# A change to a kernel

A Trainium2 kernel in Tile. Each change is traced through the code before it is run; then its result is given, and at the end why.

## The inputs

From the reference program:

~~~python
D_MODEL = 1024
BATCH = 1
SEQ = 512
DEPTH = 1
N_META = 16
BLOCK = 128
MLA_HEADS = 8
QK_NOPE = 64
QK_ROPE = 32
V_HEAD = 64
Q_LORA = 256
KV_LORA = 128
ROPE_THETA = 10000.0
MLA_WIDTH = MLA_HEADS * V_HEAD
CONV_CH = 512
CONV_K = 31
CONV_WIDTH = CONV_CH
MIX_WIDTH = MLA_WIDTH + CONV_WIDTH
IN_COLS = 2 * CONV_CH + Q_LORA + KV_LORA + QK_ROPE
N_KEYS = 128
N_EXPERTS = N_KEYS * N_KEYS
PEER_HEADS = 8
PEER_DK = 128
PEER_DK_HALF = PEER_DK // 2
PEER_TOPK = 16
PEER_CHUNK = 128
NORM_EPS = 1e-6
DEPTH_2 = 2
N_A_LAYERS = DEPTH_2 // 2
N_B_LAYERS = DEPTH_2 - N_A_LAYERS
CONV_WIDTH_2 = 3
FFN_HIDDEN = -(-8 * D_MODEL // (3 * 256)) * 256
N_HEADS = 16
N_KV_GROUPS = 4
HEADS_PER_GROUP = N_HEADS // N_KV_GROUPS
HEAD_DIM = 64
L_CMP = 32
D_CMP = 16
L_SLC = 64
N_SEL = 16
WINDOW = 512
CMP_HIDDEN = 256
Q_BLOCK = 64
N_KV_SETS = 6
RMS_EPS = 1e-5
NEG_INF = -1e30
FORCE_BONUS = 1e4
_drawn_inputs = setup_inputs
def setup_inputs(seed=0):
    out = dict(first_inputs(seed))
    for name, value in second_inputs(seed + 1).items():
        if name != "x":
            out[name + "_2"] = value
    return out
def setup_inputs(seed=0):
    import zlib
    import numpy as np
    out = dict(_drawn_inputs(seed))
    spreads = {}
    factors = {'g_q': 3.397,
     'b_conv_ln': 3.054,
     'g_out_attn': 3.25,
     'g_out_conv': 3.24,
     'g_ffn_norm': 7.147,
     'kv_norm_2': 8.0,
     'cmp_pe_k_2': 22.827,
     'cmp_pe_v_2': 60.604,
     'b_norm_2': 8.0,
     'f_norm_2': 3.506}
    for name, (base, spread) in spreads.items():
        noise = np.random.default_rng([zlib.crc32(name.encode()), seed]).standard_normal(out[name].shape)
        drawn = base * np.exp(spread * noise) if base else spread * noise
        out[name] = __import__('jax').numpy.asarray(drawn.astype(out[name].dtype))
    for name, factor in factors.items():
        out[name] = (out[name] * factor).astype(out[name].dtype)
    return out
~~~

## The kernel

This version passes the check below. Parts that the changes do not touch are left out, as marked.

~~~python
import math
from contextlib import ExitStack
import numpy as np
import concourse.bass as bass
import concourse.tile as tile
from concourse import mybir
F32 = mybir.dt.float32
F32R = mybir.dt.float32r
F16 = mybir.dt.float16
U32 = mybir.dt.uint32
AF = mybir.ActivationFunctionType
OP = mybir.AluOpType
AX = mybir.AxisListType
PSUM = bass.MemoryType.PSUM
D = 1024
T = 512
M0 = 16
TP = T + M0
HF = TP // 2
# ... lines 20 to 23 left out
def _cols_layout():
    pos = 0
    for name, n in (("g_mix", 8), ("g_ffn", 8), ("g_final", 8), ("a_norm", 8), ("kv_norm", 8), ("b_norm", 8),
                    ("f_norm0", 8), ("f_norm1", 8), ("final_norm", 8), ("g_q", 2), ("g_kv", 1), ("conv_b", 4),
                    ("g_ln", 4), ("b_ln", 4), ("g_oa", 4), ("g_oc", 4), ("conv_w", 124), ("a_conv", 24)):
        COLS[name] = (pos, n)
        pos += n
    return -(-(pos + 8) // 16) * 16 - 8
NCOL = _cols_layout()
# ... lines 33 to 39 stand in the diff
CN = 1
N0 = 20
N1 = 24
N2 = 31
N3 = 0
NDB = 1
# ... lines 46 to 52 stand in the diff
GB = 3
GU = 1
FE = (5, 10)
QG = 1
DC = ()
# ... lines 58 to 60 left out
GP_ = 2
# ... lines 62 to 73 left out
EP = (2, 3)
NN = ((0, 1), (2, 3), ())
NSAP = (("s", 1, 3), ("m", 1, 3), ("o", 1, 2))
HF_ = (5, 7)
HU = (0, 3)
# ... lines 79 to 85 stand in the diff
        self.pieces, self.la_load, self.la_split = pieces, la_load, la_split
        self.pos = self.nload = self.nsplit = 0
        self.r, self.hl, self.width = {}, {}, width
        self.on_pool = set()
    def pump(self, load_to, split_to):
# ... lines 91 to 98 left out
        while self.nsplit < min(split_to + 1, len(self.pieces)):
# ... lines 100 to 102 left out
            nc.scalar.copy(hi[:, :n], t[:, :n])
# ... lines 104 to 115 left out
    V, S, PE, GP = nc.vector, nc.scalar, nc.tensor, nc.gpsimd
# ... lines 117 to 120 left out
def _body(tc, nc, V, S, PE, GP, A, out, upto, tap, ctx):
    def pool(stack, name, bufs=1, **kw):
        if kw.get("space") != bass.MemoryType.DRAM:
# ... lines 124 to 128 left out
    xp = pool(ctx, "xp")
# ... lines 130 to 137 left out
    def psum_set(kind):
# ... lines 139 to 141 left out
        for tag, banks, bufs in PSUM_SETS[kind]:
            psums[tag] = (pool(pstack[0], f"ps_{kind}_{tag}", bufs, space=PSUM), banks)
    def bank(tag="m"):
        p, n = psums[tag]
        return p.tile([128, 512 * n], F32, name=tag)
    psum_set("gemm")
    pieces = []
    for f in range(6):
        pieces.append(A["w_in"][f])
    for p in (A["w_in"][6], A["w_uq"][0], A["w_in"][7], A["w_uq"][1], A["w_in"][8], A["w_in"][9], A["w_ukv"]):
        pieces.append(p)
    for f in range(10, 12):
        pieces.append(A["w_in"][f])
    on_pool = set()
    for d in range(8):
        if d in PW:
            on_pool.add(len(pieces))
        pieces.append(A["w_out"][d])
    for f in range(8):
        pieces.append(A["wq"][f])
    ahead = [c for c in range(128) if c % 8 < AHEAD + (c >= 128 - 8 * EXTRA)]
    runs = []
    for b in range(0, 128, RUN):
# ... lines 165 to 167 left out
        runs.append((fr[:m], sp_, fr[m:]))
    fresh = [c for f0, _, f1 in runs for c in f0 + f1]
    for n, c in enumerate(ahead + fresh):
        if n >= len(ahead) + PF or n < len(ahead) and n % 6 in PA:
            on_pool.add(len(pieces))
        pieces.append(A["u"][c])
    for f in range(24):
        pieces.append(A["a_w_in"][f])
    for d in range(8):
        pieces.append(A["a_w_out"][d])
    def ffn_pieces(i):
        for f in range(2 * NF):
            pieces.append(A["w_gu"][i, f])
        for d in range(8):
            for a, b in ((0, 8), (8, 16), (16, 22)):
                pieces.append(A["w_down"][i, d][:, a * 128:b * 128])
    ffn_pieces(0)
    for f in range(8):
        pieces.append(A["w_kv"][f])
    for q in range(4):
        pieces.append(A["w_kvv"][q])
    for f in (8, *range(8)):
        pieces.append(A["w_qg"][f])
    for d in range(8):
        pieces.append(A["w_o"][d])
# ... lines 193 to 203 left out
    ident = cst.tile([128, 128], F32, name="ident")
    nc.scalar.dma_start(ident, A["ident"])
# ... lines 206 to 209 left out
    def col(name, i=0):
        p, n = COLS[name]
        return cols[:, p + i:p + i + 1]
    def r32(ap):
        return ap.bitcast(F32)
    def split(hi, lo, src, g):
        if g is None:
            S.copy(hi, src)
            V.tensor_tensor(lo, src, r32(hi), op=OP.subtract)
        else:
            S.activation(hi, src, AF.Copy, scale=g)
            V.scalar_tensor_tensor(lo, src, g, r32(hi), op0=OP.mult, op1=OP.subtract)
    def mm3(ps, w, wc, xh, xl, first, last):
        wh, wl = w[0][:, wc:wc + 128], w[1][:, wc:wc + 128]
        PE.matmul(ps, lhsT=wh, rhs=xh, start=first, stop=False)
        PE.matmul(ps, lhsT=wh, rhs=xl, start=False, stop=False)
        PE.matmul(ps, lhsT=wl, rhs=xh, start=False, stop=last)
# ... lines 227 to 235 left out
        ps = bank()
# ... lines 237 to 243 left out
    class Norm:
# ... lines 245 to 247 left out
        def add(self, src, g=1.0, eng=None):
# ... lines 249 to 255 left out
        def blocks(self):
            return [(i, slice(i * 128, min(i * 128 + 128, self.n)), min(128, self.n - i * 128))
                    for i in range(-(-self.n // 128))]
        def rows_mm(self, ps=None):
            self.ps = bank() if ps is None else ps
            for i, sl, m in self.blocks():
                PE.matmul(self.ps[:m, i:i + 1], lhsT=self.acc[:, sl], rhs=ones[:, 0:1], start=True, stop=True)
        def rows_fin(self, dim, e):
# ... lines 264 to 266 left out
            parts = [(128, slice(0, 4))] + [(m, slice(i, i + 1)) for i, sl, m in self.blocks() if m < 128]
            for m, c in parts:
                S.activation(sd[:m, c], self.ps[:m, c], AF.Sqrt, bias=eps[:m, e:e + 1], scale=1.0 / dim)
            for m, c in parts:
                V.reciprocal(r[:m, c], sd[:m, c])
            return r
        def spread(self, r, name="rq", ps=None, own=None):
            ps = bank() if ps is None else ps
            dg = sm.tile([128, TP], F32, name="sq")
            for i, sl, m in self.blocks():
                V.tensor_scalar(dg[:m, sl], ident[:m, :m], r[:m, i:i + 1], None, op0=OP.mult)
            rb = (own or sm).tile([128, TP], F32, name=name, bufs=1)
            PE.matmul(ps[:, :T], lhsT=ones, rhs=dg[:, :T], start=True, stop=True)
            S.copy(rb[:, :T], ps[:, :T])
            if self.n > T:
# ... lines 282 to 284 left out
                S.copy(rb[:, T:], ps[:, :m])
# ... lines 286 to 289 left out
        def finish(self, dim, e, name="rB", own=None):
            return self.spread(self.rows(dim, e), name, own=own)
    def xtile(p, h="xh", l="xl", n=8, c=T, bufs=None):
        return p.tile([128, n, c], F32R, name=h, bufs=bufs), p.tile([128, n, c], F32R, name=l, bufs=bufs)
# ... lines 294 to 304 left out
    with ExitStack() as st:
        b1 = pool(st, "b1")
        wk = pool(st, "wk", 2)
# ... lines 308 to 314 left out
        vt.append(vm)
# ... lines 316 to 319 left out
        xh, xl = xtile(xp, c=TP)
        nrm = Norm(TP)
        ws.pump(0, 0)
        for k in range(8):
            split(xh[:, k], xl[:, k], hT[:, k], col("g_mix", k))
# ... lines 325 to 327 left out
        def gemm_tp(w, kc, x_h, x_l, c0=0, ps=None, ks=None):
            if ps is None:
                ps = bank("d")
            for k in ks or range(kc):
                wh, wl = (w[i][:, c0 + k * 128:c0 + k * 128 + 128] for i in range(2))
                for a in range(2):
                    o = ps[:, a * 512:a * 512 + HF]
                    sl = slice(a * HF, (a + 1) * HF)
                    PE.matmul(o, lhsT=wh, rhs=x_h[:, k, sl], start=k == 0, stop=False)
                    PE.matmul(o, lhsT=wh, rhs=x_l[:, k, sl], start=False, stop=False)
                    PE.matmul(o, lhsT=wl, rhs=x_h[:, k, sl], start=False, stop=k == kc - 1)
            return ps
        def glu_b(pb):
            tb = wk.tile([128, TP], F32, name="tb")
            V.tensor_tensor(h2(tb), halves(pb), h2(rB), op=OP.mult)
# ... lines 343 to 345 left out
        def glu_a(j, sg, pa):
            ta = wk.tile([128, TP], F32, name="tb")
            V.scalar_tensor_tensor(h2(ta), halves(pa), 0.5, h2(rB), op0=OP.mult, op1=OP.mult)
            V.scalar_tensor_tensor(cb[:, j, 14:], sg, 1.0, ta, op0=OP.add, op1=OP.mult)
        def conv_d(j, lo, hi):
            for i in range(lo, hi):
                w = col("conv_w", 31 * j + i)
                if i == lo and (lo == 0 or j in CB):
                    V.tensor_scalar(cacc[j], cb[:, j, i:i + T], w, col("conv_b", j), op0=OP.mult, op1=OP.add)
# ... lines 355 to 357 left out
        def conv_a(j, n):
            both = j in CB
            acc = wk.tile([128, T], F32, name="cva", bufs=1) if both else cacc[j]
            for i in range(n):
                w = col("conv_w", 31 * j + i)
                if i == 0:
                    S.activation(acc, cb[:, j, 0:T], AF.Identity, scale=w, bias=0.0 if both else col("conv_b", j))
# ... lines 365 to 372 left out
            if both:
                dq.append(join())
            elif n < 31:
                dq.append(conv_d(j, n, 31))
        def start_conv(j, n):
            if n:
                aq.append(conv_a(j, n))
            if j in CB or not n:
                dq.append(conv_d(j, n, 31))
# ... lines 382 to 401 left out
        def conv_norm():
# ... lines 403 to 430 left out
            for j in range(4):
                S.activation(cacc[j], cacc[j], AF.Silu, bias=col("b_ln", j), scale=col("g_ln", j))
                split(xmh[:, j], xml[:, j], cacc[j], col("g_oc", j))
# ... lines 434 to 437 left out
            rc.append(nl)
# ... lines 439 to 445 left out
        rB = nrm.finish(D, 0)
        cq = wka.tile([128, 2, T], F32, name="cq")
        nq = Norm(T)
        for j in range(2):
# ... lines 450 to 457 left out
            V.tensor_tensor(cq[:, j], ps, rB[:, M0:], op=OP.mult)
            nq.add(cq[:, j])
        ps = gemm_tp(get(), 8, xh, xl)
        nq.rows_mm()
        ckv = wka.tile([128, TP], F32, name="ckv")
        V.tensor_tensor(h2(ckv), halves(ps), h2(rB), op=OP.mult)
# ... lines 464 to 466 left out
        ps = gemm_tp(get(), 8, xh, xl)
        rq = nq.spread(rq)
        rkv = nkv.finish(128, 0, "rkv", wka)
        cqh, cql = xtile(wka, "cqh", "cql", 2)
        for j in range(2):
            V.scalar_tensor_tensor(cq[:, j], cq[:, j], col("g_q", j), rq, op0=OP.mult, op1=OP.mult)
            split(cqh[:, j], cql[:, j], cq[:, j], None)
        krf = wk.tile([64, TP], F32, name="tb")
        V.tensor_tensor(h2(krf), halves(ps)[:64], h2(rB)[:64], op=OP.mult)
        pb = gemm_tp(get(), 8, xh, xl)
        V.scalar_tensor_tensor(ckv, ckv, col("g_kv"), rkv, op0=OP.mult, op1=OP.mult)
        kvh, kvl = xtile(wka, "kvh", "kvl", 1, TP)
        split(kvh[:, 0], kvl[:, 0], ckv, None)
# ... lines 480 to 483 left out
        V.tensor_tensor(kr1, kr1, kr2, op=OP.add)
        sg = glu_b(pb)
        for a in range(0, 8, 2):
            V.tensor_copy(kh[64:96, a:a + 2], kr1[:, None].to_broadcast([32, 2, TP]))
# ... lines 488 to 512 left out
        for c in range(4):
            ps = gemm_tp(w, 1, kvh, kvl, c * 128)
            S.copy(h2(kh[0:64, 2 * c]), halves(ps)[0:64])
            V.tensor_copy(h2(kh[0:64, 2 * c + 1]), halves(ps)[64:128])
        for b in range(4):
            ps = bank()
            sl = slice(b * 128, b * 128 + 128)
            PE.matmul(ps, lhsT=kvh[:, 0, sl], rhs=w[0][:, 512:], start=True, stop=False)
            PE.matmul(ps, lhsT=kvh[:, 0, sl], rhs=w[1][:, 512:], start=False, stop=False)
            PE.matmul(ps, lhsT=kvl[:, 0, sl], rhs=w[0][:, 512:], start=False, stop=True)
            (V.tensor_copy if b % 2 else S.copy)(vt[b], ps)
        ps = bank()
        PE.matmul(ps[:M0], lhsT=ckv[:, T:], rhs=w[2][:, 512:], start=True, stop=True)
        S.copy(vm, ps[:M0])
# ... lines 527 to 531 left out
        PO = [sum(NK[:i]) for i in range(4)]
        QT = [512, 512, 384, 256, 128]
        TO = [sum(QT[:j]) for j in range(5)]
        Pb = [wkb.tile([128, sum(NK)], F32, name=f"P{z}") for z in range(3)]
        Tb = [wkb.tile([128, sum(QT)], F32, name=f"PT{z}") for z in range(2)]
# ... lines 537 to 560 left out
        def at_s(h):
            P = Pb[h % 3]
# ... lines 563 to 566 left out
            for i in range(4):
                q = qh(h)[:96, i * 128:(i + 1) * 128]
                L = M0 + 128 * (i + 1)
                if i < 3:
                    PE.matmul(views[i], lhsT=q, rhs=kh[:, h, :L], start=True, stop=True)
# ... lines 572 to 575 left out
            for i in range(4):
                L = M0 + 128 * (i + 1)
                x = P[:, PO[i]:PO[i] + L]
                m0 = sm4[:, 0, i:i + 1]
                if i < 3:
                    V.tensor_tensor_reduce(x, in0=views[i], in1=tri[:, TP - L:], scale=1.0, scalar=3.0e38,
                                           op0=OP.add, op1=OP.min, accum_out=m0)
                else:
                    V.tensor_tensor_reduce(x[:, :M0], in0=sA[:, 416:432], in1=tri[:, :M0], scale=1.0, scalar=3.0e38,
                                           op0=OP.add, op1=OP.min, accum_out=m0)
                    V.tensor_tensor_reduce(x[:, M0:], in0=sD, in1=tri[:, M0:], scale=1.0, scalar=m0,
                                           op0=OP.add, op1=OP.min, accum_out=m0)
                S.activation(x, x, AF.Exp, bias=sm4[:, 0, i:i + 1], scale=-1.0, accum_out=sm4[:, 1, i:i + 1])
                yield
        def at_n(h, ii):
            P, sm4 = Pb[h % 3], sms[h]
            if 0 in ii:
                V.reciprocal(sm4[:, 2], sm4[:, 1])
            for i in ii:
                x = P[:, PO[i]:PO[i] + M0 + 128 * (i + 1)]
                V.tensor_scalar(x, x, sm4[:, 2, i:i + 1], None, op0=OP.mult)
        def at_t(h, b):
            P, PT = Pb[h % 3], Tb[h % 4]
# ... lines 599 to 601 left out
            for j in blocks:
                n = 128 if j < 4 else M0
                for i in range(max(j - 1, 0), 4):
                    PE.transpose(pt[:n, c:c + 128], P[:, PO[i] + 128 * j:PO[i] + 128 * j + n], ident)
                    c += 128
            n = QT[blocks[0]]
            (V.tensor_copy if b in MC else S.copy)(PT[:, TO[b]:TO[b] + n], pt[:, :n])
            if b == 3:
                S.copy(PT[:M0, TO[4]:TO[4] + 128], pt[:M0, n:n + 128])
        def at_o(h, js):
# ... lines 612 to 619 left out
            if js[-1] == 4:
                na.add(ob[c])
                z = zt(c, F32R)
                XM.append((z[:, 0], z[:, 1]))
                split(*XM[c], ob[c], col("g_oa", c))
        more, done = rest(), None
        for k in range(12):
            if k == 2:
                done = next(more, 1)
                psum_set("mlb")
                xc.append(xp.tile([128, 2, 4, T], F32R, name="xh"))
                tx = xp.tile([128, 2, sum(QT)], F32, name="xl")
# ... lines 632 to 634 left out
            for b in range(4):
# ... lines 636 to 648 left out
                if done == 1 and not (aq or dq):
                    cq_.append(conv_norm())
# ... lines 651 to 653 left out
        if done == 1:
            tick(100, 100)
            cq_.append(conv_norm())
# ... lines 657 to 667 left out
    H = [hT[:, k, M0:] for k in range(8)]
    def dump():
        for k in range(8):
            nc.sync.dma_start(out[k * 128:(k + 1) * 128, :], H[k])
    if upto <= 0:
        return dump()
    with ExitStack() as st:
        with st0 as st1:
            with ExitStack() as st2:
                xq = pool(st2, "xq")
                kbd = xq.tile([128, 8, 256], F32, name="kbd")
                nc.gpsimd.dma_start(kbd, A["keys"])
                xgh, xgl = xtile(xq, "xgh", "xgl")
                def product(X, n, rname, step, evac, il, ir):
                    todo, rb, pss = [], None, {}
                    def part(d, ks):
# ... lines 684 to 687 left out
                        for k in ks:
                            mm3(pss[d], pss["w"], (d % 2) * 512 + k * 128, *X[k], k == 0, k == 3)
                    def done(e):
                        step()
                        t = xq.tile([128, T], F32, name="tn", bufs=2)
                        V.tensor_tensor(t, pss[e], rb, op=OP.mult)
                        V.tensor_tensor(H[e], t, H[e], op=OP.add)
# ... lines 695 to 711 left out
                product(XM, na, "rB", cstep, lambda d: None, *IL[0])
# ... lines 713 to 715 left out
                def low(d):
                    V.scalar_tensor_tensor(xgl[:, d], H[d], col("g_ffn", d), r32(xgh[:, d]), op0=OP.mult, op1=OP.subtract)
                def enter_p(d):
                    S.activation(xgh[:, d], H[d], AF.Copy, scale=col("g_ffn", d))
                    if d:
                        low(d - 1)
                    nrm.add(H[d], eng=GP if d < P2 else V)
                    if d == 7:
                        low(7)
# ... lines 725 to 733 stand in the diff
                r4 = rB = None
                prev = None
                sS = []
                def scores(h, qT):
                    if h == 0:
# ... lines 739 to 742 left out
                        PE.matmul(ps[:, i * 256:(i + 1) * 256], lhsT=qT[:, i * 128:(i + 1) * 128],
                                  rhs=kbd[:, h], start=True, stop=True)
                    for i in range(4):
                        S.activation(sS[2 * i + h // 4][:, h % 4].rearrange("p a n -> p (a n)"), ps[:, i * 256:(i + 1) * 256],
                                     AF.Copy, scale=r4[:, i:i + 1])
# ... lines 748 to 757 stand in the diff
                    qT = xq.tile([128, T], F32, name="qT", bufs=2)
                    S.copy(qT, ps)
                    if h == 0:
                        r4 = nrm.rows(D, 0)
                    elif h == 1:
                        rB = nrm.spread(r4, "rB")
                    if prev is not None:
                        scores(*prev)
                    prev = (h, qT)
                    for k in ((), (0, 1))[h] if h < 2 else (h,):
                        norm_x(k)
                scores(*prev)
                dup = gx.tile([128, len(GROUPS), 128], F32, name="dup")
                xt = []
# ... lines 772 to 778 stand in the diff
                    S.copy(xt[a], ps)
            ig = pool(st1, "ig")
            wk = pool(st1, "wk2", 2)
            iop = ig.tile([128, 128, 2], F16, name="iop")
            nc.gpsimd.dma_start(iop, A["iop"])
            dr = pool(ctx, "dr", 1, space=bass.MemoryType.DRAM)
            gd = dr.tile([NSB, 128, 128, SUB], F32, name="gd")
            ad = {c: dr.tile([128, TD], F32, name=f"ad{c}") for c in ahead}
            def u_chunk(c, p, bufs=3):
                w = ws.get()
                ps = bank()[:, :TD]
                mm_late(ps, w, 0, [xnh[:, k, :TD] for k in range(8)], [xnl[:, k, :TD] for k in range(8)])
# ... lines 791 to 815 stand in the diff
                yield
                for n, (a, v, j) in enumerate(todo):
                    if n + GB - 1 < len(todo):
                        load(*todo[n + GB - 1])
# ... lines 820 to 847 stand in the diff
                    if gat and next(gat[0], 1):
                        gat.pop(0)
            def top16(chains):
                for dv, di, src, tmp in chains:
                    V.max(dv[:, 0:8], src)
# ... lines 853 to 861 left out
            def rank(i, heads):
                if 0 in heads:
                    rk[i] = (wk.tile([128, 8, 2, 16], F32, name="sv", bufs=1),
                             wk.tile([128, 8, 2, 16], U32, name="si", bufs=1),
                             wk.tile([128, 8, 16], F32, name="ts", bufs=1),
                             wk.tile([128, 8, 16], U32, name="tp", bufs=1))
                sv, si, ts, tp = rk[i]
                for h in heads:
                    ch = []
                    for u in range(4):
                        tmp = wk.tile([128, 128], F32, name="tmp", bufs=4)
                        ch.append((sv[:, h + u // 2, u % 2], si[:, h + u // 2, u % 2],
# ... lines 874 to 879 left out
                    for u in range(2):
                        c = wk.tile([128, 112], F32, name="cand", bufs=2)
                        s0, s1 = sv[:, h + u, 0], sv[:, h + u, 1]
                        V.tensor_tensor(c[:, 0:64].rearrange("p (a b) -> p a b", a=4),
                                        s0[:, 0:4, None].to_broadcast([128, 4, 16]),
                                        s1[:, None, :].to_broadcast([128, 4, 16]), op=OP.add)
                        V.tensor_tensor(c[:, 64:112].rearrange("p (a b) -> p a b", a=12),
                                        s0[:, 4:16, None].to_broadcast([128, 12, 4]),
                                        s1[:, None, 0:4].to_broadcast([128, 12, 4]), op=OP.add)
                        tmp = wk.tile([128, 128], F32, name="tmp", bufs=4)
                        ch.append((ts[:, h + u], tp[:, h + u], c, tmp[:, :112]))
                    top16(ch)
                    yield 3.0
            def decode(i):
                sv, si, ts, tp = rk.pop(i)
                tpf = tp.rearrange("p h k -> p (h k)")
                ii = wk.tile([128, 8, 128], U32, name="ol")[:, :4]
# ... lines 897 to 906 left out
                V.tensor_tensor(fl[:, 2:4], fl[:, 2:4], fl[:, 4, None].to_broadcast([128, 2, 128]), op=OP.mult)
# ... lines 908 to 910 left out
                V.tensor_tensor(ge, ts, ts[:, :, 0:1].to_broadcast([128, 8, 16]), op=OP.subtract)
                yield 2.2
                S.activation(ge, ge, AF.Exp)
                for p in range(2):
                    sif = wk.tile([128, 16, 8, 2], F16, name="sif", bufs=1)
                    S.copy(sif, si[:, :, p].rearrange("p h a -> p a h")[:, :, :, None]
                           .to_broadcast([128, 16, 8, 2]))
                    eq = wk.tile([128, 16, 128], F16, name="o0", bufs=1)
                    V.tensor_tensor(eq.rearrange("p a (n t) -> p a n t", t=2),
                                    fl[:, p].rearrange("p (n t) -> p n t", t=2)[:, None]
                                    .to_broadcast([128, 16, 64, 2]),
                                    iop[:, 0:16, None, :].to_broadcast([128, 16, 64, 2]), op=OP.is_equal)
                    yield 1.3
                    e = eq.rearrange("p a (h k t) -> p (a h) k t", h=8, t=2)
                    V.tensor_tensor(e, e, sif.rearrange("p a h t -> p (a h) t")[:, :, None, :]
                                    .to_broadcast([128, 128, 8, 2]), op=OP.mult)
# ... lines 927 to 931 left out
                gs = wk.tile([128, 2, 8], F32, name="gs", bufs=1)
                V.tensor_reduce(gs[:, 0], ge, op=OP.add, axis=AX.X)
                V.reciprocal(gs[:, 1], gs[:, 0])
                V.tensor_tensor(ge, ge, gs[:, 1, :, None].to_broadcast([128, 8, 16]), op=OP.mult)
                yield 1.0
# ... lines 937 to 943 stand in the diff
                    gat.append(gathered())
                    gstep()
                    if i * 8 >= NSB:
                        return
                pt = bank()
                for p in range(3):
                    PE.transpose(pt[:, p * 128:(p + 1) * 128], id01[:, p], ident)
                tk = wk.tile([128, 4, 128], F16, name="tk")
                S.copy(tk[:, 0:2].rearrange("p a n -> p (a n)"), pt[:, 0:256])
# ... lines 953 to 956 left out
            def onehots(tk, s):
                def bc(r):
                    return tk[:, r, s * SUB:(s + 1) * SUB].rearrange("p (b t) -> p b t", t=2)[:, :, None, :] \
                        .to_broadcast([128, SUB // 2, 128, 2])
                ib = iop[:, None].to_broadcast([128, SUB // 2, 128, 2])
                o1 = wk.tile([128, SUB // 2, 128, 2], F16, name="o1")
                o0 = wk.tile([128, SUB // 2, 128, 2], F16, name="o0", bufs=1)
                oh = wk.tile([128, SUB // 2, 128, 2], F16, name="oh")
                ol = wk.tile([128, SUB // 2, 128, 2], F16, name="ol")
                V.tensor_tensor(o1, ib, bc(1), op=OP.is_equal)
                yield 1.3
                V.tensor_tensor(o0, ib, bc(0), op=OP.is_equal)
                yield 1.8
                V.tensor_tensor(oh, o0, bc(2), op=OP.mult)
                yield 1.8
                V.tensor_tensor(ol, o0, bc(3), op=OP.mult)
                yield 1.8
                return o1, oh, ol
            def build_g(i, s, o1, oh, ol):
                stg = wk.tile([128, 128, SUB], F32, name="stg")
                for q in range(SUB // 4):
                    ps = bank()
                    for t in range(4):
                        tt = 4 * q + t
                        l = o1[:, tt // 2, :, tt % 2]
# ... lines 982 to 987 left out
            def routing():
# ... lines 989 to 991 left out
                for n, i in enumerate(tiles):
# ... lines 993 to 997 left out
                    for s in range(min(8, NSB - 8 * i)):
                        a = yield from onehots(tk, s)
                        late.append((i, s) + a)
# ... lines 1001 to 1008 left out
            for c in ahead:
                a = u_chunk(c, wk)
                nc.scalar.dma_start(ad[c], a)
                budget = min(budget, 0.0) + BUD
# ... lines 1013 to 1026 left out
        vs_ = pool(st, "vs", 4)
        order = [f0 + sp_ + f1 for f0, sp_, f1 in runs]
        order[0] = runs[0][0] + runs[0][2] + runs[0][1]
        vst = Stream(nc, vs_, "vr", vs_, "vh", "vl", [A["vr"][c * 128:c * 128 + 128, h * 512:h * 512 + 512] for o in order for h in range(2) for c in o],
                     3, 2, 512)
        gt, aw, nw = {}, {}, {}
# ... lines 1033 to 1040 stand in the diff
            aw[c] = pk.tile([128, TD], F32, name="act", bufs=6)
            nc.sync.dma_start(aw[c], ad[c])
        def w_prod(c):
            r = c // RUN
            a = aw[c]
            V.tensor_tensor(a.rearrange("p (b t) -> p b t", t=SUB), a.rearrange("p (b t) -> p b t", t=SUB),
                            gt[r][:, :, c % RUN, :], op=OP.mult)
        def w_split(c):
            a = aw.pop(c)
            hi = pk.tile([128, TD], F32R, name="wth", bufs=RUN + 2)
            lo = pk.tile([128, TD], F32R, name="wtl", bufs=RUN + 2)
            split(hi, lo, a, None)
# ... lines 1053 to 1056 left out
        def v_pass(r, h, steps, after=None):
            acc = [bank("d") for _ in range(2)]
            for j, c in enumerate(order[r]):
                w = vst.get()
                for d in range(4):
                    mm3(acc[d // 2][:, (d % 2) * 512:(d % 2) * 512 + TD], w, d * 128, nw[c][0], nw[c][1],
# ... lines 1063 to 1065 left out
                if j in GV:
# ... lines 1067 to 1071 left out
            for d in range(2):
                k = 4 * h + 2 * d
                V.tensor_tensor(hT[:, k:k + 2, M0:M0 + TD], acc[d].rearrange("p (a t) -> p a t", a=2)[:, :, :TD],
                                hT[:, k:k + 2, M0:M0 + TD], op=OP.add)
# ... lines 1076 to 1078 left out
        def enter(ks):
            if ks[0] == 0:
                st9["n"] = Norm(T), Norm(T)
                st9["x"] = xtile(xp)
                gfa = sm.tile([128, 16], F32, name="gfa", bufs=1)[:, :8]
                V.tensor_tensor(gfa, cols[:, slice(COLS["g_final"][0], COLS["g_final"][0] + 8)],
                                cols[:, slice(COLS["a_norm"][0], COLS["a_norm"][0] + 8)], op=OP.mult)
                st9["g"] = gfa
            for k in ks:
                split(st9["x"][0][:, k], st9["x"][1][:, k], H[k], st9["g"][:, k:k + 1])
            for k in ks:
                st9["n"][0].add(H[k])
                st9["n"][1].add(H[k], col("g_final", k))
        def skew(seq, ahead_):
            st_ = {}
            for j, c in enumerate(seq):
                if c is not None:
                    st_.setdefault(j - ahead_, []).insert(0, (w_prod, c))
                    st_.setdefault(j - ahead_ + 1, []).append((w_split, c))
# ... lines 1098 to 1117 left out
        for j, c in enumerate(sp_[6 - nf:]):
            steps0.setdefault(j, []).append((load_a, c))
        for r in range(len(runs)):
# ... lines 1121 to 1123 left out
            else:
                steps0.setdefault(LG, []).append((load_g, 1))
# ... lines 1126 to 1131 left out
            for j, c in enumerate(sp_):
                steps.setdefault(max(0, len(f0) + j - 2), []).append((load_a, c))
# ... lines 1134 to 1145 left out
    with ExitStack() as st:
        la = pool(st, "la")
        wk = pool(st, "wk3", 2)
# ... lines 1149 to 1158 left out
        yh, yl = xtile(la, "yh", "yl")
        R = None
        for j in range(8):
            ps = prod()
            if R is None:
# ... lines 1164 to 1173 left out
                R = n2.spread(t[:, 3], "rB", bank("d"))
# ... lines 1175 to 1177 left out
                first.append(gemm(ws.get(), xh, xl))
# ... lines 1179 to 1185 left out
            V.tensor_scalar(u, cv[:, 0:T], col("a_conv", 3 * j), None, op0=OP.mult)
            for i in (1, 2):
                V.scalar_tensor_tensor(u, cv[:, i:i + T], col("a_conv", 3 * j + i), u, op0=OP.mult, op1=OP.add)
# ... lines 1189 to 1192 left out
            split(yh[:, j], yl[:, j], y, None)
            V.scalar_tensor_tensor(H[j], H[j], col("g_final", j), r1, op0=OP.mult, op1=OP.mult)
        nrm = Norm(T)
        for d in range(8):
            ps = gemm(ws.get(), yh, yl)
            V.tensor_tensor(H[d], ps, H[d], op=OP.add)
            if d == 0:
                xh, xl = xtile(xp)
            split(xh[:, d], xl[:, d], H[d], col("f_norm0", d))
            nrm.add(H[d])
    if upto <= 3:
        return dump()
    def ffn(xh, xl, nrm, after, ends=None):
        with ExitStack() as st:
            fp = pool(st, "fp")
            wk = pool(st, "wkf", 2)
            ah, al = xtile(fp, "ah", "al", NF)
            pn = gemm(ws.get(), xh, xl)
            r = nrm.rows(D, 1)
            for f in range(NF):
                ps, pu = pn, gemm(ws.get(), xh, xl)
                if f == 0:
                    rB = nrm.spread(r, "rB")
# ... lines 1216 to 1218 left out
                V.tensor_tensor(t, ps, rB[:, :T], op=OP.mult)
                S.activation(t, t, AF.Silu)
                V.tensor_tensor(t, t, rB[:, :T], op=OP.mult)
                a = wk.tile([128, T], F32, name="fa")
                V.tensor_tensor(a, pu, t, op=OP.mult)
                split(ah[:, f], al[:, f], a, None)
            for d in range(8):
                if d == 7 and ends is not None:
                    pss = [bank() for _ in range(2)]
                    w = [ws.get()]
                    def part(z, fs):
                        for f in fs:
                            sl = slice(z * 256, z * 256 + 256)
                            mm3(pss[z][:, :256], w[f // 8], f % 8 * 128, ah[:, f, sl], al[:, f, sl], f == 0, f == NF - 1)
# ... lines 1233 to 1245 left out
                    for _ in range(3):
# ... lines 1247 to 1253 left out
                V.tensor_tensor(H[d], ps, H[d], op=OP.add)
                after(d)
    st8 = {}
    def after0(d):
        if d == 0:
            st8["n"] = Norm(T)
            st8["x"] = xtile(xp)
        split(st8["x"][0][:, d], st8["x"][1][:, d], H[d], col("kv_norm", d))
        st8["n"].add(H[d])
# ... lines 1263 to 1265 left out
    with ExitStack() as stB:
# ... lines 1267 to 1281 left out
        def cmp_a(g, x):
            for _ in cmp_s(g, x):
                pass
            return x.rearrange("p h n -> p (h n)")
        def cmp_s(g, x):
# ... lines 1287 to 1296 left out
            V.tensor_reduce(mn[:, 0], x, op=OP.min, axis=AX.X)
            yield
            V.tensor_tensor(x, x, mn[:, 0, :, None].to_broadcast([128, 16, 32]), op=OP.subtract)
# ... lines 1300 to 1302 left out
            V.tensor_reduce(mn[:, 1], x, op=OP.add, axis=AX.X)
# ... lines 1304 to 1309 left out
            V.tensor_tensor(x, x, mn[:, 2, :, None].to_broadcast([128, 16, 32]), op=OP.mult)
        def cmp_b(g, xf):
            pt = bank()
            for i in range(4):
                PE.transpose(pt[:, i * 128:(i + 1) * 128], xf[:, i * 128:(i + 1) * 128], ident)
            S.copy(PTc[:, g], pt)
        qs, bt = {}, {}
        def head(h):
# ... lines 1318 to 1320 left out
            (GP.tensor_copy if QG else S.copy)(q[hi0:hi0 + 64], src)
# ... lines 1322 to 1326 left out
        with ExitStack() as stC:
            with ExitStack() as stD:
# ... lines 1329 to 1335 left out
                def w1_load():
                    if w1s:
                        w1t.append(dp.tile([128, 1024], F32, name="w1t", bufs=5))
                        nc.gpsimd.dma_start(w1t[-1], A["w1"][w1s.pop(0)])
                for _ in range(5):
# ... lines 1341 to 1343 left out
                for f in range(8):
# ... lines 1345 to 1347 left out
                    if f == 0:
                        rB = nrm.spread(r4, "rB")
                    kf = dp.tile([128, T], F32, name="kf", bufs=2)
                    V.tensor_tensor(kf, ps, rB[:, :T], op=OP.mult)
# ... lines 1352 to 1368 left out
                for q in range(4):
                    w = ws.get()
                    for i in range(4):
                        o = pv[i // 2][:, (i % 2) * 512:(i % 2) * 512 + 512]
                        for kk in range(2):
                            k = 2 * q + kk
                            sl = slice(i * 128, (i + 1) * 128)
# ... lines 1376 to 1435 left out
        with ExitStack() as stC:
# ... lines 1437 to 1443 left out
            Tb.append([sm.tile([128, TP], F32, name="sq") for _ in range(2)] + [pb[:, 3840:], pa[:, 3840:3968]])
# ... lines 1445 to 1447 left out
            def at_s(u):
                h, s = unit(u)
                sg = 4 * s + h // 4
                P = Pb[u % 3]
# ... lines 1452 to 1454 left out
                for i in range(4):
# ... lines 1456 to 1469 left out
                    for e in ((0, 1) if i == 1 else (i,)):
                        L = 128 * (e + 1)
# ... lines 1472 to 1475 left out
                        S.activation(x, y, AF.Exp, bias=sm4[:, 0, e:e + 1], scale=-1.0,
                                     accum_out=sm4[:, 1, e:e + 1])
# ... lines 1478 to 1487 left out
            def at_t(u, b):
                P, PT = Pb[u % 3], Tb[u % 4]
# ... lines 1490 to 1501 left out
            def at_o(u, js):
# ... lines 1503 to 1508 left out
                for j in js:
                    for z in range(2):
                        PT = Tb[(u + z) % 4]
# ... lines 1512 to 1556 left out
        S.activation(H[d], H[d], AF.Copy, scale=col("final_norm", d))
    outd = out.rearrange("(d p) t -> p d t", p=128)
    def ends(z, ps):
        n = st8["n"]
        sl = slice(z * 256, z * 256 + 256)
# ... lines 1562 to 1565 left out
        S.activation(h, h, AF.Copy, scale=col("final_norm", 7))
# ... lines 1567 to 1593 left out
    I = {k: np.asarray(v) for k, v in I.items()}
# ... lines 1595 to 1708 left out
~~~

## The check

Each version is built for the chip and then run in the instruction-level simulator with its race detector on. The run must end, and the outputs must be finite and agree with the reference within bounds. A version can fail by a data race, a semaphore race, a deadlock, NaN or inf, wrong values, a read of memory that it has not written, or a refusal by the build. The simulator fills memory that was never written with NaN and refuses most reads of bytes that still belong to an earlier tile. Tile gives a tile its slot at its first write; tiles of one tag take their slots in the order in which the code first writes them, while other ready work may be reordered; a deadlock over slots is found when the kernel is built.

## Change 1, to the kernel above

~~~diff
--- before.py
+++ after.py
@@ -33,7 +33,7 @@
 AHEAD = 5
 EXTRA = 4
 PRE = 2
-BUD = 5.0
+BUD = 4.9
 NA = 4
 NB = 1
 ND = 2
@@ -46,7 +46,7 @@
 NB_ = 0
 RUN = 8
 SUB = 16
-GROUPS = ((64, 2), (32, 4))
+GROUPS = ((64, 2), (32, 4), (16, 8))
 TD = T - sum(n for n, _ in GROUPS)
 NSB = TD // SUB
 GR = (0, 3)
@@ -79,7 +79,7 @@
 OJ = (((), (0,), ()), ((1,), (), (2, 3)))
 PF = 5
 PA = tuple(range(6))
-GV = (1, 2, 4, 6)
+GV = (1, 2, 4, 5, 7)
 class Stream:
     def __init__(self, nc, raw, rtag, split, htag, ltag, pieces, la_load, la_split, width=1024):
         self.nc, self.raw, self.rtag, self.sp, self.htag, self.ltag = nc, raw, rtag, split, htag, ltag
@@ -725,9 +725,9 @@
                 product(XC, rc[0], "rq", lambda: None, enter_p, *IL[1])
                 if upto <= 1:
                     return dump()
-                xnh, xnl = xtile(xp)
+                xnh, xnl = xtile(xp, c=TD)
                 gx = pool(st, "gx", side="right")
-                xg = xq.tile([128, len(GROUPS), 8, 128], F32, name="xg")
+                xg = xq.tile([128, 2, 8, 128], F32, name="xg")
                 groups = []
                 for n, P in GROUPS:
                     groups.append((T - n if not groups else groups[-1][0] - n, n, P))
@@ -748,10 +748,11 @@
                 def norm_x(k):
                     tn = xq.tile([128, T], F32, name="tn", bufs=2)
                     V.scalar_tensor_tensor(tn, H[k], col("g_ffn", k), rB[:, :T], op0=OP.mult, op1=OP.mult)
-                    split(xnh[:, k], xnl[:, k], tn, None)
+                    split(xnh[:, k], xnl[:, k], tn[:, :TD], None)
                     for a, (t0, n, P) in enumerate(groups):
-                        V.tensor_copy(xg[:, a, k].rearrange("p (b t) -> p b t", b=P),
-                                      tn[:, None, t0:t0 + n].to_broadcast([128, P, n]))
+                        if a < 2:
+                            V.tensor_copy(xg[:, a, k].rearrange("p (b t) -> p b t", b=P),
+                                          tn[:, None, t0:t0 + n].to_broadcast([128, P, n]))
                 for h in range(8):
                     w = ws.get()
                     ps = gemm(w, xgh, xgl)
@@ -772,7 +773,9 @@
                 for a, (t0, n, P) in enumerate(groups):
                     V.tensor_copy(dup[:, a].rearrange("p (b t) -> p b t", b=P),
                                   ident[:, None, t0 - 384:t0 - 384 + n].to_broadcast([128, P, n]))
-                    xt.append(gx.tile([128, 1024], F32, name="xt", bufs=len(GROUPS)))
+                    if a == 2:
+                        break
+                    xt.append(gx.tile([128, 1024], F32, name="xt", bufs=2))
                     ps = bank("d")
                     for k in range(8):
                         PE.transpose(ps[:, k * 128:(k + 1) * 128], xg[:, a, k], ident)
@@ -791,25 +794,37 @@
                 a = p.tile([128, TD], F32, name="act", bufs=bufs)
                 S.activation(a, ps, AF.Gelu)
                 return a
-            gix = gx.tile([128, len(GROUPS), 64], U32, name="gix")
-            gga = gx.tile([128, len(GROUPS), 64], F32, name="gga")
-            gdt = gx.tile([128, len(GROUPS), 64], F32, name="gdt")
+            def parts(name, dt, sizes):
+                t = gx.tile([128, sum(sizes)], dt, name=name)
+                return [t[:, sum(sizes[:a]):sum(sizes[:a + 1])] for a in range(len(sizes))]
+            gix = parts("gix", U32, [128 // P for _, _, P in groups])
+            gga = parts("gga", F32, [128 // P for _, _, P in groups])
+            gdt = parts("gdt", F32, [128 // P for _, _, P in groups])
             def pick(eg):
                 for a, (t0, n, P) in enumerate(groups):
                     ps = bank()
                     PE.matmul(ps[:, :256], lhsT=dup[:, a], rhs=eg.rearrange("p a n -> p (a n)"), start=True, stop=True)
                     m = 128 // P
+                    if n % 32:
+                        x = wk.tile([128, 2, P, m], F32, name="o0", bufs=1)
+                        V.tensor_tensor(x, ps[:, :256].rearrange("p (z b j) -> p z b j", z=2, b=P),
+                                        own[:, None, :, None].to_broadcast([128, 2, P, m]), op=OP.mult)
+                        for b in range(1, P):
+                            V.tensor_tensor(x[:, :, 0], x[:, :, 0], x[:, :, b], op=OP.add)
+                        V.tensor_copy(gix[a], x[:, 0, 0])
+                        V.tensor_copy(gga[a], x[:, 1, 0])
+                        continue
                     for b in range(P):
                         r = slice(b * n, b * n + n)
-                        V.tensor_copy(gix[r, a, :m], ps[r, b * m:b * m + m])
-                        V.tensor_copy(gga[r, a, :m], ps[r, 128 + b * m:128 + b * m + m])
+                        V.tensor_copy(gix[a][r], ps[r, b * m:b * m + m])
+                        V.tensor_copy(gga[a][r], ps[r, 128 + b * m:128 + b * m + m])
             def gathered():
                 todo = [(a, v, j) for a, (t0, m, P) in enumerate(groups) for v in (0, 1) for j in range(128 // P)]
                 tiles = []
                 def load(a, v, j):
                     g = gx.tile([128, 1024], F32, name="row", bufs=GB)
                     GP.indirect_dma_start(out=g, out_offset=None, in_=A["vr" if v else "ur"],
-                                          in_offset=bass.IndirectOffsetOnAxis(ap=gix[:, a, j:j + 1], axis=0))
+                                          in_offset=bass.IndirectOffsetOnAxis(ap=gix[a][:, j:j + 1], axis=0))
                     tiles.append(g)
                 for t in todo[:GB - 1]:
                     load(*t)
@@ -820,28 +835,43 @@
                     g = tiles.pop(0)
                     t0, m, P = groups[a]
                     L = 128 // P
+                    if len(xt) == a:
+                        xs = gx.tile([128, 8, 128], F32, name="row", bufs=GB)
+                        for k in range(8):
+                            V.scalar_tensor_tensor(xs[:, k].rearrange("p (b t) -> p b t", b=P),
+                                                   H[k][:, None, t0:t0 + m].to_broadcast([128, P, m]), col("g_ffn", k),
+                                                   rB[:, None, t0:t0 + m].to_broadcast([128, P, m]),
+                                                   op0=OP.mult, op1=OP.mult)
+                        xt.append(gx.tile([128, 1024], F32, name="xt", bufs=2))
+                        for z in range(2):
+                            ps = bank()
+                            for k in range(4):
+                                PE.transpose(ps[:, k * 128:(k + 1) * 128], xs[:, 4 * z + k], ident)
+                            S.copy(xt[a][:, 512 * z:512 * z + 512], ps)
                     if not v:
                         V.scalar_tensor_tensor(g, g, 1.0, xt[a], op0=OP.mult, op1=OP.mult,
-                                               accum_out=gdt[:, a, j:j + 1])
+                                               accum_out=gdt[a][:, j:j + 1])
                         if j == L - 1:
-                            S.activation(gdt[:, a, :L], gdt[:, a, :L], AF.Gelu)
-                            V.tensor_tensor(gdt[:, a, :L], gdt[:, a, :L], gga[:, a, :L], op=OP.mult)
+                            S.activation(gdt[a], gdt[a], AF.Gelu)
+                            V.tensor_tensor(gdt[a], gdt[a], gga[a], op=OP.mult)
                     elif j == 0:
-                        gac[a] = gx.tile([128, 1024], F32, name="xt", bufs=len(GROUPS))
-                        V.tensor_scalar(gac[a], g, gdt[:, a, 0:1], None, op0=OP.mult)
+                        gac[a] = gx.tile([128, 1024], F32, name="xt", bufs=2)
+                        V.tensor_scalar(gac[a], g, gdt[a][:, 0:1], None, op0=OP.mult)
                     else:
-                        V.scalar_tensor_tensor(gac[a], g, gdt[:, a, j:j + 1], gac[a], op0=OP.mult, op1=OP.add)
+                        V.scalar_tensor_tensor(gac[a], g, gdt[a][:, j:j + 1], gac[a], op0=OP.mult, op1=OP.add)
                     yield
                     if v and j == L - 1:
                         ps = bank()
                         for k in range(8):
                             PE.matmul(ps[:, k * m:(k + 1) * m], lhsT=gac[a][:, k * 128:(k + 1) * 128],
-                                      rhs=fold[:, a, :m], start=True, stop=True)
+                                      rhs=fold[a], start=True, stop=True)
                         h = hT[:, :, M0 + t0:M0 + t0 + m]
                         V.tensor_tensor(h, ps[:, :8 * m].rearrange("p (k t) -> p k t", k=8), h, op=OP.add)
-            fold = gx.tile([128, len(GROUPS), 64], F32, name="fold")
+            fold = parts("fold", F32, [n for _, n, P in groups])
             for a, (t0, n, P) in enumerate(groups):
-                V.tensor_reduce(fold[:, a, :n], ident.rearrange("p (b t) -> p t b", b=P), op=OP.add, axis=AX.X)
+                V.tensor_reduce(fold[a], ident.rearrange("p (b t) -> p t b", b=P), op=OP.add, axis=AX.X)
+            own = gx.tile([128, 8], F32, name="own")
+            V.tensor_reduce(own, ident.rearrange("p (b t) -> p b t", b=8), op=OP.add, axis=AX.X)
             gat, gac = [], {}
             def gstep(n=1):
                 for _ in range(n):
@@ -937,7 +967,7 @@
                 return id01
             def turn(i, id01):
                 if i == 3:
-                    eg = wk.tile([128, 2, 128], F32, name="eg", bufs=1)
+                    eg = wk.tile([128, 8, 128], F32, name="o1")[:, :2]
                     V.scalar_tensor_tensor(eg[:, 0], id01[:, 0], 128.0, id01[:, 1], op0=OP.mult, op1=OP.add)
                     V.tensor_copy(eg[:, 1], id01[:, 2])
                     pick(eg)
@@ -1033,8 +1063,9 @@
         def load_g(r):
             if r < len(runs):
                 gt[r] = pk.tile([128, NSB, RUN, SUB], F32, name="gt", bufs=2)
-                for b in range(0, NSB, NSB // GP_):
-                    sl = slice(b, b + NSB // GP_)
+                m = -(-NSB // GP_)
+                for b in range(0, NSB, m):
+                    sl = slice(b, min(b + m, NSB))
                     nc.gpsimd.dma_start(gt[r][:, sl].rearrange("p b i t -> p b (i t)"),
                                         gd[sl, :, RUN * r:RUN * (r + 1)].rearrange("b p i t -> p b (i t)"))
         def load_a(c):
~~~

### Trace

1. Hunks in order.
- `BUD` 5.0 to 4.9: pacing only.
- `GROUPS` gains `(16, 8)`: `TD`, `NSB`, `groups`, `dup` change.
- `GV`: five positions where there were four.
- `xnh, xnl` become 400 columns; `xg` is fixed at two groups.
- `norm_x` splits `tn[:, :TD]` and fills `xg` for `a < 2`.
- The `xt` loop breaks at `a == 2`; tag `xt` keeps two slots.
- `gix`, `gga`, `gdt`, `fold` become lists of views made by `parts`; `pick` gains a masked path in tag `o0`; `own` is new.
- `gathered` builds a third `xt` in place, through `xs` of tag `row`.
- `eg` moves to tag `o1`.
- `load_g` uses a ceiling step.

2. Constants. `TD` = 512 - 112 = 400 and `NSB` = 400 // 16 = 25. The groups are (448, 64, 2), (416, 32, 4), (400, 16, 8). In `dup`, `t0 - 384` is 64, 32, 16, and P times n is 128 each time, so `dup[:, a]` is filled exactly. In `load_g`, m = -(-25 // 2) = 13, so the slices are 0:13 and 13:25, which cover 25 blocks. In `turn`, `i * 8 >= NSB` at i = 3 is 24 >= 25, false. One sub-block s = 0 then covers tokens 384 to 399 and group 2 starts at 400. The counts agree.

3. `xnh`, `xnl` with 400 columns. `split(xnh[:, k], xnl[:, k], tn[:, :TD], None)` writes 400 columns and `u_chunk` reads `[:, k, :TD]`. These match. A 400-column fp32 output is 1600 bytes, inside one 2 KiB bank.

4. `xg` and `xt` for groups 0 and 1. The loop breaks at a = 2 after the copy into `dup[:, 2]`, so `xg[:, 2]` is never indexed. `xt` holds two tiles when it ends.

5. Does `pick` use legal partitions? For n = 64 and 32 the old path starts at multiples of 32. For n = 16 the branch `if n % 32` is taken and full 128-partition operands are used. `own[p, b]` is the sum of `ident[p, 16b:16b+16]`, hence 1 only for b = p // 16. `x` is [128, 2, 8, 16] from `ps[:, :256]`, 2 x 8 x 16 = 256 elements. Only one PSUM tensor enters the multiply, in line with the Trainium skill's PSUM page, which permits a VectorE instruction at most one PSUM tensor input. Summing b = 1..7 into b = 0 leaves column j of the partition's own block. The value is an index below 16384, exact in fp32. `gix[2]` is [128, 16], as is `x[:, 0, 0]`. `own` is assigned before `pick` is first called from `turn`, and its reduction writes all 8 columns.

6. Do the tags `o0` and `o1` hold? `x` takes 1024 bytes in the `o0` tag, whose largest tile takes 4096. `eg` as [128, 8, 128] F32 is 4096 bytes, the same as `o1` at 8 x 128 x 2 x 2. Could `eg` wait on an `o1` tile held in `late`? `decode` already takes an `ol` slot while `late` may hold an `ol` tile, and `ol` and `o1` have the same depth. The lines that drain `late` are left out, so this remains a small open risk without a finding.

7. Tag `xt`, two slots. First writes in code order are xt0, xt1, gac0, gac1, xt2, gac2. gac0 comes at a = 0, v = 1, j = 0, after the last read of xt0. gac1 comes after the last read of xt1. Before xt2 comes, gac0 is done: its last reader is the fold matmul at the end of group 0. Before gac2 comes, gac1 is done: its fold matmul ends group 1. No cycle arises in this tag.

8. Tag `row`, with `GB = 3` in the kernel text, so three slots. Before the loop, `for t in todo[:GB - 1]` loads items 0 and 1. Trip n = 0: `load(*todo[2])` fills the third slot, then `g = tiles.pop(0)` gives row 0, which is read in place. Trip n = 1: row 3 is loaded and needs row 0's slot, which row 0's product has released. So in each trip, after the load, rows n, n + 1 and n + 2 own all three slots.

9. Where does group 2 begin? Group 0 has 2 x 64 = 128 items, group 1 has 2 x 32 = 64 and group 2 has 2 x 16 = 32, so `todo` has 224. Trip n = 192 is a = 2, v = 0, j = 0, where `len(xt) == a` is 2 == 2. First `n + GB - 1 < len(todo)`, 194 < 224, holds, so `load` creates row 194, i.e. (2, 0, 2). Row 194 takes the slot of row 191, the last `v` row of group 1, once that has been accumulated. Slots now hold rows 192, 193 and 194. Then `g` is popped as row 192, still unread.

10. Next comes `xs = gx.tile([128, 8, 128], F32, name="row", bufs=GB)` and its first write in the k loop. It is a fourth tile of a three-slot tag. Which of the three can be released before it?
- Row 192 is read by `V.scalar_tensor_tensor(g, g, 1.0, xt[a], ...)` with a = 2, which needs `xt[2]`.
- `xt[2]` is written by `S.copy` from the transposes of `xs`.
- Row 193 is item (2, 0, 1) and row 194 is item (2, 0, 2); both have the same reader form with `xt[2]`.
So every release that could free a slot waits for `xs`, and `xs` waits for one of those releases.

11. Could reordering rescue it? Tiles of one tag get slots in the order of their first writes in the code, and the DMA writes of rows 192, 193 and 194 all precede the write of `xs`. Moving other ready work, such as `build_g` or the u chunks, frees no `row` slot. Popping from `tiles` is only Python bookkeeping and releases nothing, because the later read of `g` still counts as an accessor. Is the third load skipped near here? Only from n = 222 on. The cycle stands on every schedule.

12. Correction check on step 8: might a skipped load leave a slot free at n = 192? No; `todo` continues by 32 items, so the lookahead is full.

13. Remaining places. The reads of `H[k]` for tokens 400 to 415 precede any update of those columns, since groups 0 and 1 add to 448 and up and to 416 to 447, and `v_pass` covers only `M0:M0 + TD`. `rB` is the norm row that `spread` wrote across 512 columns. Two PSUM banks from `bank()` take four 128-column transposes each, 2 KiB. Space: `xnh` and `xnl` shrink, `eg` loses 1 KiB, and `gx` grows by about half a kilobyte; no total can be formed, but growth is small.

14. Weighing. The arithmetic of the third group, its masking and its block counts check out. The certain fault is the slot cycle in tag `row` at trip 192: `xs` needs a slot that only readers of `xt[2]` can free, and `xt[2]` is made from `xs`. The forecast is a deadlock, found when the kernel is built.

Verdict before the run: it deadlocks (chance of passing: 3 in 100).

### Result

The version deadlocked.

~~~text
DeadlockException: Deadlock detected!
Tile vr_14880 (needed by I-14881, InstDMACopy from kernel.py::96) is waiting for a slot of tag 'vr' (without tag= or offset=, a tile's tag is its name) of pool 'vs' (bufs=4); all of that tag's slots are held by vr_14707, vr_14816, vr_14834, vr_14857.
Tile row_14783 (needed by I-14784, InstTensorScalarPtr from kernel.py::841) is waiting for a slot of tag 'row' (without tag= or offset=, a tile's tag is its name) of pool 'gx' (bufs=3); all of that tag's slots are held by row_14679, row_14729, row_14779.
If the tiles on a line above must be live at the same time, raise bufs= for their tag or give some of them another tag.
  line 1736, in kernel: with tile.TileContext(nc) as tc:
~~~

## Trying a fix

Steps 9 and 10 found it: `row_14783` is `xs`, and `row_14679`, `row_14729` and `row_14779` are rows 192, 193 and 194, which wait for `xt[2]`; the `vr` wait likely follows. Building `xs` before the lookahead load lets it take row 191's slot.

~~~diff
--- before.py
+++ after.py
@@ -831,6 +831,4 @@
                 yield
                 for n, (a, v, j) in enumerate(todo):
-                    if n + GB - 1 < len(todo):
-                        load(*todo[n + GB - 1])
                     g = tiles.pop(0)
                     t0, m, P = groups[a]
@@ -849,4 +847,6 @@
                                 PE.transpose(ps[:, k * 128:(k + 1) * 128], xs[:, 4 * z + k], ident)
                             S.copy(xt[a][:, 512 * z:512 * z + 512], ps)
+                    if n + GB - 1 < len(todo):
+                        load(*todo[n + GB - 1])
                     if not v:
                         V.scalar_tensor_tensor(g, g, 1.0, xt[a], op0=OP.mult, op1=OP.mult,
~~~

At trip 192 only rows 192 and 193 hold slots, so `xs` takes row 191's. Its transposes release it, and row 194 can follow; `xt[2]` takes the slot of `xt[1]`. No tile grows, so space is unchanged. The remaining risk is a second fault: the left-out calls of `gstep` must advance `gathered` 225 times before `enter`, where the old schedule needed 193, and PSUM tile order is only partly visible. Chance of passing: 80 in 100.

The patched version passed the check.

The run confirms the order of slots; the patched version was not run on a chip. The patch cures the fault for the check and keeps the whole change. It gives up starting item 194's gather before `xs` is built. The forecast's "225 times" is one short: the opening `yield`, 224 items and the last fold take 226 calls, and the old schedule took 194, not 193. Raising `GB` alone would not help, since the lookahead loads `todo[n + GB - 1]` and so fills the added slot too. A tag of its own for `xs`, or `bufs=GB + 1` in both `row` calls with the lookahead unchanged, would give `xs` a slot at 4096 bytes a partition; neither was run, and the printed lines do not show whether the space is there.

## Why change 1 failed

A tile keeps its slot until all its accessors are done, and a tag has only `bufs` slots; that comes from Tile's rules. Before the change, `xt` for both groups was filled from `xg`, outside tag `row`, before the gathers began. Every tile of the ring was then a gathered row whose reader needed nothing further from the ring.

On a chip. The build stops while the instructions are being ordered, so no program exists and nothing reaches a chip.

The trace in hindsight. The forecast was right, by the right cause; steps 9 and 10 decided it. Step 13 is off on space, without bearing on the result. `gx` grows by 288 bytes a partition, not about half a kilobyte: `dup` adds 512 and `own` 32, while `gix`, `gga`, `gdt` and `fold` give back 64 each. The smaller `xnh` and `xnl` free nothing, since their tags in `xp` are sized to the largest tile, that of `xtile(xp, c=TP)`. Step 6's doubt about `o1` rested on left-out lines; the patched version keeps `eg` in `o1` and passes, so it does not deadlock there.

To carry over. When a change makes a new tile in the tag of a prefetch ring, count the ring's tiles still unread at that point, the just-issued load included, and check whether their release needs the new tile, directly or through another tile. If such tiles hold every slot of the tag, the build deadlocks; one slot that can be freed without the new tile is enough for it.
